# A change to a kernel

A Trainium2 kernel in raw Bass. Each change is traced through the code before it is run; then its result is given, and at the end why.

## The inputs

From the reference program:

~~~python
D_MODEL = 1024
BATCH = 1
SEQ = 512
DEPTH = 2
CHUNK = 64
N_META = 16
N_A_LAYERS = DEPTH // 2
N_B_LAYERS = DEPTH - N_A_LAYERS
D_RNN = 3 * D_MODEL // 2
N_LRU_BLOCKS = 16
LRU_BLOCK = D_RNN // N_LRU_BLOCKS
LRU_C = 8.0
CONV_A_WIDTH = 4
N_FOX_HEADS = 16
FOX_HEAD_DIM = D_MODEL // N_FOX_HEADS
Q_BLOCK = 128
D_FF = ((8 * D_MODEL // 3 + 255) // 256) * 256
CONV_F_WIDTH = 3
DN_ALPHA = (2 * DEPTH) ** 0.25
DN_BETA = (8 * DEPTH) ** -0.25
LN_EPS = 1e-5
SSD_D_INNER = D_MODEL
SSD_HEADDIM = 64
SSD_HEADS = SSD_D_INNER // SSD_HEADDIM
SSD_GROUPS = 2
SSD_STATE = 128
SSD_CONV = 5
SSD_CHUNK = 128
MLSTM_D = D_MODEL
MLSTM_HEADS = 8
MLSTM_HEADDIM = MLSTM_D // MLSTM_HEADS
MLSTM_CHUNK = 128
GLA_HEADS = 4
GLA_DK = D_MODEL // 2
GLA_DV = D_MODEL
GLA_HEAD_DK = GLA_DK // GLA_HEADS
GLA_HEAD_DV = GLA_DV // GLA_HEADS
GLA_RANK = 16
GLA_TAU = 16.0
GLA_CHUNK = 64
FFN_DIM = 11 * D_MODEL // 4
FFN_CONV = 3
NORM_EPS = 1e-6
SSD_XBC = SSD_D_INNER + 2 * SSD_GROUPS * SSD_STATE
def setup_inputs(seed=0):
    out = dict(first_inputs(seed))
    for name, value in second_inputs(seed + 1).items():
        if name != "x":
            out[name + "_2"] = value
    return out
def setup_inputs(seed=0):
    import zlib
    import numpy as np
    out = dict(_drawn_inputs(seed))
    spreads = {}
    factors = {'a_b_r': 25.186, 'a_b_i': 8.0, 'ab_ig_bias_2': 8.0}
    for name, (base, spread) in spreads.items():
        noise = np.random.default_rng([zlib.crc32(name.encode()), seed]).standard_normal(out[name].shape)
        drawn = base * np.exp(spread * noise) if base else spread * noise
        out[name] = jnp.asarray(drawn.astype(out[name].dtype))
    for name, factor in factors.items():
        out[name] = (out[name] * factor).astype(out[name].dtype)
    return out
~~~

## The kernel

This version passes the check below. Parts that the changes do not touch are left out, as marked.

~~~python
from contextlib import ExitStack
import concourse.bass as bass
from concourse import mybir
import numpy as np
F32 = mybir.dt.float32
ALU = mybir.AluOpType
ACT = mybir.ActivationFunctionType
AXX = mybir.AxisListType.X
ds = bass.ds
P = 128
D = 1024
KD = D // P
# ... lines 13 to 15 left out
T2 = SEQ
HALF = T1 // 2
# ... lines 18 to 20 left out
NF = DFF // P
SLOTS = 4
BUFS = 4
# ... lines 24 to 26 left out
UNITS = {}
# ... lines 28 to 31 left out
    UNITS[_name] = _u
    _u += _count
N_UNITS = _u
# ... lines 35 to 47 left out
BODIES, CHUNKS = {}, {}
CHUNK_LAST = []
# ... lines 50 to 52 left out
    BODIES[_name], CHUNKS[_name] = _b, len(CHUNK_LAST)
# ... lines 54 to 59 left out
class Chain:
    def __init__(self, eng, sem):
        self.eng, self.sem, self.n, self.at = eng, sem, 0, 0
# ... lines 63 to 69 left out
        self.at = i * per
    def end(self, trips):
        assert self.n - self.start == self.per, ("per", self.n - self.start)
        self.n += (trips - 1 + self.begin) * self.per
        self.at = 0
def build(nc, x_t, units, cols, gate_w2, out):
    ctx = ExitStack()
    with ctx:
# ... lines 78 to 81 left out
        X = sb("residual", [P, KD, T1])
        Z = sb("stream", [P, KD, T1])
        A = sb("acts", [P, NF, T1])
        W = sb("w_ring", [P, SLOTS, KD, P])
        PAR = sb("params", [P, N_COLS])
        ID = sb("identity", [P, P])
# ... lines 88 to 92 left out
        LOWER = sb("keep_l_ge_s", [P, P])
        UPPER = sb("keep_l_le_s", [P, P])
        NORM_MU = sb("norm_mu", [P, T1])
        NORM_R = sb("norm_r", [P, T1])
        SMALL = sb("small", [P, 192])
        SCR = sb("scratch", [P, 20200])
        PS = ctx.enter_context(nc.psum_tensor("psum", [P, 8, 512], F32))
        PSF = PS[:, :, :].rearrange("p b c -> p (b c)")
        SQ_AT = 0
        def scratch(at, *shape):
            n = int(np.prod(shape))
            v = SCR[:, at:at + n]
            if len(shape) == 2:
                v = v.rearrange("p (a b) -> p a b", a=shape[0])
            if len(shape) == 3:
                v = v.rearrange("p (a b c) -> p a b c", a=shape[0], b=shape[1])
            return v
        def ps_tile(bank, T, rows=P):
# ... lines 111 to 115 left out
        def col(name, k=0, rows=P):
            if isinstance(k, int):
                return PAR[0:rows, COLS[name] + k:COLS[name] + k + 1]
            return PAR[0:rows, ds(k + COLS[name], 1)]
        w_full = [sem(f"w_full{b}") for b in range(SLOTS)]
        w_started = sem("w_started")
        tile_full = sem("tile_full")
        tile_free = sem("tile_free")
# ... lines 124 to 135 left out
        def S(name):
            if name not in sems:
                sems[name] = sem(name)
            return sems[name]
# ... lines 140 to 167 left out
        def weight(q, n):
            return q_sb[:, 4 * q + n - 1, :, :]
        def kept(q, n, H):
            return q_st[:, 4 * q + n - 1, 0:H]
        def quad_bank(q, p, H):
            return PS[:, 3 * q + BANK_OF[p], 0:H]
        def product_done(i, b, p, q, before=0):
            return i * 14 + (14 * (b + 1 - before) + POS[p, q] + 1)
        def weight_ready(i, b, n, q):
            return i * 8 + (8 * b + 4 * q + n)
        def copy_done(i, b, n, q, before=0):
            return i * 8 + (8 * (b + 1 - before) + 2 * (n - 1) + q + 1)
        def add_done(i, b, what, q, before=0):
            return i * 6 + (6 * (b + 1 - before) + 2 * ("11", "22", "12").index(what) + q + 1)
        def moving_ready(chunk, n):
            return 4 * chunk + n
        def out_of(name):
            return {"lru": "lru_out", "fox": "fox_out", "mix": "mix_out", "gla": "gla_out"}.get(name, name)
        def z_ready(name, k):
            last = CHUNK_LAST[CHUNKS[out_of(name)] + {"lru": 1, "fox": 0, "mix": 1, "gla": 0}.get(name, 3)]
            return add_done(0, last - 1 + k // 4, "12", (k // 2) % 2)
        def slot_left(u):
            plain = 0
            for name, first in UNITS.items():
                end = min([x for x in UNITS.values() if x > first], default=N_UNITS)
                if name in BODIES and first <= u < end:
                    body, j = divmod(u - first, 4)
                    b, q = BODIES[name] + body, j // 2
                    if j % 2:
                        return [(q_product, product_done(0, b, 4, q)), (q_weight, weight_ready(0, b, 3, q))]
                    return [(q_product, product_done(0, b, 2, q)), (q_weight, weight_ready(0, b, 4, q))]
                if name == "fox_f" and first <= u < end:
                    return [(fx_product, fx_done(0, 6))]
# ... lines 201 to 212 stand in the diff
        block = ctx.enter_context(nc.Block())
# ... lines 214 to 220 stand in the diff
        TILES["end"] = n
        CH = [(P * q, P) for q in range(SEQ // P)] + [(SEQ, META)]
        STEPS = [(ch, hh) for ch in range(len(CH)) for hh in range(2)]
        NS = len(STEPS)
        FX_STEPS = KD * NS
        fx_q, fx_k = [scratch(1056 * q, 2, T1) for q in range(2)], [scratch(2112 + 1056 * q, 2, T1) for q in range(2)]
# ... lines 227 to 232 left out
        FX_GATES = (64, 0)
        FX_ORDER = (1, 2, 6, 7, 4, 5, 3)
        fx_product, fx_weight, fx_moving = S("fx_product"), S("fx_weight"), S("fx_moving")
        fx_kept, fx_added, fx_turned, fx_values, fx_gate = S("fx_kept"), S("fx_added"), S("fx_turned"), S("fx_values"), S("fx_gate")
        FX_PIECES = (((0, 1), (0, 2)), ((0, 6),), ((0, 7),), ((0, 4), (0, 5)), ((0, 3), (1, 1)), ((1, 2), (1, 6)), ((1, 7),),
                     ((1, 4), (1, 5)), ((1, 3),), ("turn",))
        def fx_done(Q, p):
            return 7 * Q + FX_ORDER.index(p) + 1
        def fx_summed(Q, what):
            return 3 * Q + ("11", "22", "12").index(what) + 1
# ... lines 243 to 256 left out
        def fox_pe(pe, unit, buffer_free, gemm, gemm_tokens, h):
            def product(i, q, p):
                Q = 2 * i + q
                slot = lambda row: unit(UNITS["fox"] + 4 * i, 0, 0, 2 * q + row)
                if p == 1:
                    if Q > 0:
                        pe.wait_ge(fx_kept, fx_state(Q - 1, 4))
# ... lines 264 to 266 left out
                    weights, moving = lambda k: W[:, s, k, :], lambda k: h(k)[:, 0:HALF]
                if p == 2:
                    if Q > 0:
                        pe.wait_ge(fx_added, fx_summed(Q - 1, "12"))
                    s = slot(0)
                    weights, moving = lambda k: W[:, s, 4 + k, :], lambda k: h(4 + k)[:, 0:HALF]
                if p == 6:
                    pe.wait_ge(fx_weight, 4 * Q + 2)
                    pe.wait_ge(fx_moving, 2)
                    pe.wait_ge(fx_kept, fx_state(Q, 1))
                    weights, moving = lambda k: weight(q, 2)[:, k, :], lambda k: fx_tb[:, 1, k, :]
                if p == 7:
                    pe.wait_ge(fx_weight, 4 * Q + 3)
                    pe.wait_ge(fx_moving, 3)
                    pe.wait_ge(fx_kept, fx_state(Q, 2))
                    weights, moving = lambda k: weight(q, 3)[:, k, :], lambda k: fx_tb[:, 2, k, :]
                if p == 4:
                    pe.wait_ge(fx_moving, 4)
                    pe.wait_ge(fx_kept, fx_state(Q, 3))
                    s = slot(1)
                    weights, moving = lambda k: W[:, s, 4 + k, :], lambda k: fx_tb[:, 3, k, :]
                if p == 5:
                    pe.wait_ge(fx_weight, 4 * Q + 1)
                    pe.wait_ge(fx_added, fx_summed(Q, "11"))
                    weights, moving = lambda k: weight(q, 1)[:, k, :], lambda k: fx_tb[:, 0, k, :]
                if p == 3:
                    pe.wait_ge(fx_weight, 4 * Q + 4)
                    pe.wait_ge(fx_added, fx_summed(Q, "22"))
                    weights, moving = lambda k: weight(q, 4)[:, k, :], lambda k: h(4 + k)[:, HALF:T1]
                for k in range(4):
                    if Q == 0 and p in (1, 2):
                        pe.wait_ge(*when("ffn0", "x", (k if p == 1 else 4 + k) + 1))
                    mm = nc.tensor.matmul(fx_bank(p), weights(k), moving(k), start=(p in (1, 2, 5) and k == 0), stop=(k == 3),
                                          skip_group_check=True)
                mm.then_inc(fx_product, 1)
            def turn_values(i):
                pe.wait_ge(fx_kept, fx_state(2 * i + 1, 4))
                pe.wait_ge(fx_added, fx_summed(2 * i + 1, "12"))
# ... lines 305 to 313 left out
            def scores(m):
                i, n, ch, hh, qs, qn, ke = fox_place(m)
                base = fox_scores_at(m)
                if n == 0:
                    pe.wait_ge(fx_kept, fx_state(2 * i, 4))
                    pe.wait_ge(fx_added, fx_summed(2 * i, "12"))
                    pe.wait_ge(S("fx_sel"), 2 * i + 2)
                freed = i * NS if n < 2 else m - 1 if n < 8 else m
                if freed > 0:
                    pe.wait_ge(S("fx_exp"), freed)
                apart(pe)
                for a, b in [(0, min(ke, 512))] + ([(512, ke)] if ke > 512 else []):
                    da = max(a, qs)
                    mm = nc.tensor.matmul(PSF[0:qn, base + a:base + b], fx_q[i % 2][:, hh, qs:ke], fx_k[i % 2][:, hh, a:b], start=True, stop=(da >= b))
                    if da < b:
                        mm = nc.tensor.matmul(PSF[0:qn, base + da:base + b], MASK_ID[0:qn, 0:qn], MASK_ADD[0:qn, da - qs:b - qs],
                                              start=False, stop=True)
                mm.then_inc(S("fx_s"), 1)
            def turn(m):
                i, n, ch, hh, qs, qn, ke = fox_place(m)
                pe.wait_ge(S("fx_share"), m + 1)
                if m >= 2:
                    pe.wait_ge(S("fx_pt"), m - 1)
                apart(pe)
                for kb in range(ch + 1):
                    ks, kn = CH[kb]
                    at = P * kb if kb < 4 else 16
                    mm = nc.tensor.transpose(PS[0:kn, m % 2, at:at + qn], fx_p[0:qn, m % 2, ks:ks + kn], ID[0:qn, 0:qn])
                mm.then_inc(S("fx_tr"), 1)
            def weigh(m):
                i, n, ch, hh, qs, qn, ke = fox_place(m)
                half = slice(64 * hh, 64 * hh + 64)
# ... lines 346 to 374 left out
        def fox_act(act, c, full):
            def keep(i, q, p):
                Q, scale = 2 * i + q, 1.0 if q else 0.125
                n = (1, 6, 7, 4).index(p) + 1
                act.wait_ge(fx_product, fx_done(Q, p))
                if p == 4 and q == 0:
                    for hh in range(2):
                        half = slice(64 * hh, 64 * hh + 64)
# ... lines 383 to 549 left out
        NC4 = T2 // P
# ... lines 551 to 563 left out
        sd_sel = SMALL[:, 120:136]
        SD_PICK = A[:, :, :].rearrange("p n t -> p (n t)")[0:48, 16 * T1:16 * T1 + 2048].rearrange("p (h c) -> p h c", h=16)
        row_g, row_m = (A[0:48, q, 0:T2] for q in (20, 21))
        MIXC = sb("mixer_columns", [P, 2, 4, 48])
        g_cols, fl_cols = (MIXC[:, q, :, :] for q in range(2))
# ... lines 569 to 572 left out
        ML_NEG_M = sb("mlstm_rows", [48, T2])
# ... lines 574 to 588 left out
            pe.wait_ge(tile_free, BUFS + TILES["ssd_pre"])
# ... lines 590 to 595 left out
                    mm = nc.tensor.matmul(PS[:, TILES["ssd_pre"] % 2, 64 * j:64 * j + 64], h(k)[:, P * j:P * j + P], W[:, s, k, 0:64],
                                          start=(k == 0), stop=(k == KD - 1))
# ... lines 598 to 600 left out
            def tile(name, t):
                buffer_free(name, 0, 0, t, 2)
                s = unit(UNITS[name], 0, 0, t)
                gemm((TILES[name] + t) % 2, [(s, 0, KD)], h, T2).then_inc(tile_full, 1)
# ... lines 605 to 614 left out
                tile("ssd_pre", 1 + t)
# ... lines 616 to 630 left out
            tile("ssd_pre", 4)
            tile("ssd", 0)
# ... lines 633 to 636 left out
            tile("ssd", 1)
# ... lines 638 to 646 left out
            tile("ssd", 2)
            turn_x(0)
            tile("ssd", 3)
# ... lines 650 to 655 left out
            tile("ssd", 4)
            turn_x(2)
            tile("ssd", 5)
            turn_x(3)
            tile("ssd", 6)
            turn_x(4)
            tile("ssd", 7)
# ... lines 663 to 668 left out
            tile("ssd", 8)
            turn_x(6)
            tile("ssd", 9)
# ... lines 672 to 696 left out
                    tile("ssd", 10 + n // 2)
            entering(11)
            def decay(hd):
                if hd == 0:
                    pe.wait_ge(S("sd_h"), 12)
                if hd == 1:
                    pe.wait_ge(S("sd_t"), 12)
                if hd >= 2:
                    pe.wait_ge(S("sd_fall"), hd - 1)
                for d in range(2):
                    r = slice(32 * d, 32 * d + 16)
                    mm = nc.tensor.matmul(PS[:, 2 + 2 * (hd % 2) + d, :], SD_PICK[r, hd, :], SD_ROWS[r, :], start=True, stop=True)
                mm.then_inc(S("sd_args"), 1)
# ... lines 710 to 748 left out
        def ssd_act(act, c, full):
# ... lines 750 to 752 left out
            a.activation(mx_raw, PS[:, TILES["ssd_pre"] % 2, 0:256], ACT.Copy).then_inc(tile_free, 1)
# ... lines 754 to 767 left out
                a.activation(A[:, 8 + k, 0:T2], PS[:, (TILES["ssd"] + 8 + k) % 2, :], ACT.Silu).then_inc(tile_free, 1)
# ... lines 769 to 804 left out
            def square(k):
                act.wait_ge(S("sd_out"), k + 1)
                a.activation(sd_sq[k], A[:, k, 0:T2], ACT.Square).then_inc(S("sd_sq"), 1)
            for hd in range(16):
# ... lines 809 to 811 left out
                for d in range(2):
                    for j in range(NC4):
                        at = T2 * d + P * j
# ... lines 815 to 839 left out
        def ssd_dve(dve, c, log1p_of_exp):
# ... lines 841 to 845 left out
            dve.wait_ge(tile_free, BUFS + TILES["ssd_pre"] + 1)
# ... lines 847 to 860 left out
            for q in range(12):
# ... lines 862 to 876 left out
                if q == 9:
# ... lines 878 to 881 left out
                    v.tensor_scalar(ML_NEG_M[0:40, :], row_m[0:40, :], -1.0, None, ALU.mult).then_inc(S("mx_m"), 1)
            dve.wait_ge(S("mx_mp"), 1)
            for d in range(2):
                own = slice(32 * d, 32 * d + 8)
                ins = v.tensor_tensor(fl_cols[:, :, own], quarters(PS[:, 5, 0:256])[:, :, own], mx_cs[:, :, 32 * d + 16:32 * d + 24], ALU.add)
            ins.then_inc(S("mx_fm"), 1)
            def weighted(n):
                g, step, d = SD_BLOCKS[n]
                j = from_chunk(step, d)
                if n % 6 == 0:
                    dve.wait_ge(S("sd_xtc"), 4 * (g + 1))
                if n >= 3:
                    dve.wait_ge(S("sd_s"), n - 2)
                v.tensor_tensor(by_head(sd_xw[:, n % 3, :]), by_head(sd_xt[:, j, T2 * g:T2 * g + T2]), heads_of(w_cols, j, d, g), ALU.mult).then_inc(S("sd_xw"), 1)
            def state(n):
# ... lines 897 to 907 left out
                v.tensor_tensor(now, now, psum, ALU.add).then_inc(S("sd_h"), 1)
# ... lines 909 to 922 left out
            def with_dt(p):
# ... lines 924 to 928 left out
                for d in range(2):
                    at = 32 * d + 2 * p
# ... lines 931 to 937 left out
            def output(p):
# ... lines 939 to 941 left out
                dve.wait_ge(tile_free, BUFS + TILES["ssd"] + 8 + p + 1)
                v.tensor_tensor(y, y, A[:, 8 + p, 0:T2], ALU.mult).then_inc(S("sd_out"), 1)
# ... lines 944 to 952 left out
        def ssd_norm(dve, c):
            v = nc.vector
            for g in range(2):
                dve.wait_ge(S("sd_std"), g + 1)
                c(v.reciprocal(sd_rms[:, g, :], sd_rms[:, g, :]))
                for k in range(4 * g, 4 * g + 4):
                    v.scalar_tensor_tensor(out=A[:, k, 0:T2], in0=A[:, k, 0:T2], scalar=col("ssd_norm", k), in1=sd_rms[:, g, :],
                                           op0=ALU.mult, op1=ALU.mult).then_inc(S("sd_norm"), 1)
        def ssd_pool(pool, c):
            g_ = nc.gpsimd
            pool.wait_ge(q_added, z_ready("ffn1", KD - 1))
            c(g_.tensor_tensor(sd_sel[0:48, :], ID[0:48, 0:16], ID[0:48, 32:48], ALU.add))
            g_.tensor_tensor(AFTER, UPPER[:, :], ID[:, :], ALU.subtract)
            g_.tensor_tensor(PRIOR, LOWER[:, :], ID[:, :], ALU.subtract)
            g_.tensor_copy(SD_PICK, sd_sel[0:48, :].rearrange("p (h o) -> p h o", o=1).to_broadcast([48, 16, P])).then_inc(S("sd_consts"), 1)
        ml_q, ml_k = scratch(0, T2), scratch(512, T2)
        ml_v, ml_o = scratch(1024, NC4, 130), scratch(1544, NC4, P)
        ml_m, ml_d, ml_h = scratch(2056, T2), scratch(2568, 2, NC4, T2), scratch(6664, NC4, P)
        ml_nd, ml_ad, ml_ss, ml_sq = scratch(7176, 2), scratch(7178, 2), scratch(7180, 4), scratch(7184, P)
        def mlstm_tile(pe, unit, buffer_free, gemm, gemm_tokens, h, i, j):
            buffer_free("mlstm", i, 4, j, 2)
            s = unit(UNITS["mlstm"], i, 4, j)
            bank = (TILES["mlstm"] + j) % 2
            if j % 4 < 2:
# ... lines 977 to 1007 stand in the diff
                        js = range(0, t + 1) if d == 0 else range(t, NC4)
                        for j in js:
# ... lines 1010 to 1083 stand in the diff
                    ins = v.tensor_scalar(ml_h[:, t, :], ml_h[:, t, :], ml_ss[:, t:t + 1], None, ALU.mult)
# ... lines 1085 to 1105 stand in the diff
        gl_q, gl_k, gl_v, gl_sr = scratch(0, T2), scratch(512, T2), scratch(1024, NC4, 256), scratch(2048, NC4, 256)
        gl_x, gl_ab, gl_bc = scratch(3072, 2, T2), scratch(4096, 2, T2), scratch(5120, 2, T2)
        gl_qi, gl_ki, gl_ke = scratch(6144, 2, T2), scratch(7168, 2, T2), scratch(8192, 2, T2)
        gl_kt, gl_dec, gl_st = scratch(9216, 2, NC4, P), scratch(10240, 2, NG), scratch(10256, 2, NG, 256)
        gl_att, gl_y, gl_sq, gl_ss = scratch(14352, 2, NC4, GC), scratch(14864, NC4, 256), scratch(15888, NC4, 256), scratch(16912, NC4)
        gl_reset, gl_lr, gl_ws = scratch(17424, 2, T2), scratch(18448, T2), scratch(19472, P)
# ... lines 1112 to 1118 left out
        def gla_pe(pe, unit, buffer_free, gemm, gemm_tokens, h):
            pe.wait_ge(tile_free, BUFS + TILES["gla_pre"])
            s = unit(UNITS["gla_pre"], 0, 0, 0)
            gemm(TILES["gla_pre"] % 2, [(s, 0, KD)], h, T2, 0, 48, ready=lambda k: when("glain", "x", k + 1)).then_inc(tile_full, 1)
            def tile(t):
                buffer_free("gla", 0, 0, t, 2)
                s = unit(UNITS["gla"], 0, 0, t)
                bank = (TILES["gla"] + t) % 2
                if t % 6 >= 2:
                    gemm_tokens(bank, s, h, [(0, P * q, P * q, P) for q in range(NC4)]).then_inc(tile_full, 1)
                else:
                    gemm(bank, [(s, 0, KD)], h, T2).then_inc(tile_full, 1)
# ... lines 1131 to 1147 left out
            for n in range(GLA_HEADS):
# ... lines 1149 to 1169 left out
                pe.wait_ge(tile_free, BUFS + TILES["gla"] + 6 * n + 4)
# ... lines 1171 to 1191 left out
        def gla_act(act, c, full):
# ... lines 1193 to 1195 left out
            a_.activation(gl_lr[0:48, :], PS[0:48, TILES["gla_pre"] % 2, :], ACT.Copy).then_inc(tile_free, 1)
            bank = lambda j: (TILES["gla"] + j) % 2
            def query_key(n):
                full("gla", 0, 0, 6 * n)
                a_.activation(gl_q, PS[:, bank(0), :], ACT.Copy, scale=float(P) ** -0.5).then_inc(tile_free, 1)
                full("gla", 0, 0, 6 * n + 1)
                a_.activation(gl_k, PS[:, bank(1), :], ACT.Copy).then_inc(tile_free, 1)
            def finish(n):
                for a in range(2):
                    act.wait_ge(S("gl_yt"), 2 * n + a + 1)
                    a_.activation(A[:, 2 * n + a, 0:T2], PS[:, 2 + a, :], ACT.Copy, scale=col("gla_norm", 2 * n + a)).then_inc(S("gl_out"), 1)
            query_key(0)
            for n in range(GLA_HEADS):
                act.wait_ge(S("gl_lg"), n + 1)
                for d in range(2):
                    a_.activation(gl_x[:, d, :], PS[:, 2 + d, :], ACT.Identity, bias=col("gate_b", n + 4 * d)).then_inc(S("gl_lx"), 1)
                for d in range(2):
                    act.wait_ge(S("gl_abs"), 2 * n + d + 1)
                    a_.activation(gl_ab[:, d, :], gl_ab[:, d, :], ACT.Exp, scale=-1.0).then_inc(S("gl_ex"), 1)
# ... lines 1215 to 1311 left out
        def _(pe):
            def unit(base, i, per, j):
                u = base + j
                slot = u % SLOTS
                if isinstance(i, int):
                    pe.wait_ge(w_full[slot], 16 * ((u + i * per) // SLOTS + 1))
                else:
                    pe.wait_ge(w_full[slot], i * (16 * (per // SLOTS)) + 16 * (u // SLOTS + 1))
                return slot
# ... lines 1321 to 1349 left out
            def quads(i, b, u0, h, T, chunk, src, ready=None):
                H = T // 2
# ... lines 1352 to 1462 left out
                        def blocks(bank):
                            for b, t, n in parts(T1):
                                for x, (q, k) in enumerate(pieces):
                                    mm = nc.tensor.matmul(PS[:, bank + b, 0:n], W[:, s, q, :], rc[:, k, t:t + n],
                                                          start=(x == 0), stop=(x == len(pieces) - 1))
                                    if o == 2 and b == 1 and x == 0:
                                        mm.then_inc(w_started, 1)
                            return mm
# ... lines 1471 to 1499 left out
        def _(act):
# ... lines 1501 to 1504 left out
            def full(name, i, per, j):
                act.wait_ge(tile_full, i * per + (TILES[name] + j + 1))
            def copies(i, b, T, states=(1, 2, 3)):
                H = T // 2
# ... lines 1509 to 1513 left out
            def down(name, b, T):
                H = T // 2
# ... lines 1516 to 1665 left out
            def moving(chunk, n, h, src, H, T):
                first, second = lambda a, z: src(0, h, a, z), lambda a, z: src(h, 2 * h, a, z)
                t = lambda m: combo(chunk, m, h)[:, :, 0:H]
                if n == 1:
                    if chunk >= 2:
                        dve.wait_ge(q_product, product_done(0, CHUNK_LAST[chunk - 2], 3, 1))
                    ins = v.tensor_tensor(t(1), first(H, T), first(0, H), ALU.subtract)
                if n == 2:
                    dve.wait_ge(q_moving, moving_ready(chunk, 1))
                    ins = v.tensor_tensor(t(2), second(H, T), t(1), ALU.subtract)
                if n == 3:
                    ins = v.tensor_tensor(t(3), second(H, T), first(H, T), ALU.subtract)
                if n == 4:
                    dve.wait_ge(q_moving, moving_ready(chunk, 2))
                    ins = v.tensor_tensor(t(4), second(0, H), t(2), ALU.subtract)
                ins.then_inc(q_moving, 1)
# ... lines 1682 to 1962 left out
    at = [0]
# ... lines 1964 to 2069 left out
        for what, at_, n in (("dt", 0, 16), ("fg", 16, 8), ("ig", 24, 8)):
# ... lines 2071 to 2093 left out
~~~

## The check

Each version is built for the chip and then run in the instruction-level simulator with its race detector on. The run must end, and the outputs must be finite and agree with the reference within bounds. A version can fail by a data race, a semaphore race, a deadlock, NaN or inf, wrong values, a read of memory that it has not written, or a refusal by the build. The simulator fills memory that was never written with NaN and refuses most reads of bytes that still belong to an earlier tile.

## Change 1, to the kernel above

~~~diff
--- before.py
+++ after.py
@@ -201,12 +201,19 @@
                 if name == "fox" and first <= u < end:
                     Q, j = divmod(u - first, 2)
                     return [(fx_product, fx_done(Q, 4 if j else 2)), (fx_weight, 4 * Q + (3 if j else 4))]
+                if name == "mlstm" and first + 3 <= u < end:
+                    i, j = divmod(u - first, 4)
+                    if i == 0:
+                        return [(ml_qk_product, 1)]
+                    if j < 2:
+                        return [(ml_qk_product, ml_qk_done(i - 1, 4 if j else 2)), (ml_qk_weight, 4 * (i - 1) + (3 if j else 4))]
+                    return [(ml_vo_product, ml_vo_done(i, 4 if j == 3 else 2)), (ml_vo_weight, VO_WEIGHT + 4 * i + (3 if j == 3 else 4))]
                 if first <= u < end:
                     following = [x for x, at in UNITS.items() if at == u + 1]
                     if following and following[0] in BODIES:
                         return [(q_product, product_done(0, BODIES[following[0]], 1, 0))]
                     return [(w_started, plain + u - first + 2)]
-                plain += 0 if name in BODIES or name == "fox" else end - first
+                plain += 0 if name in BODIES or name == "fox" else 4 if name == "mlstm" else end - first
         KS = {"lru_out": (8, 4), "fox_out": (8,), "mix_out": (8, 8), "gla_out": (8,)}
         for f in FFNS:
             KS[f] = (8, 8, 6)
@@ -214,7 +221,7 @@
         TILES = {}
         n = 0
         for name, count in [("lru", 48), ("lru_out", 0), ("ffn0", 0), ("fox_f", 1), ("fox", 0), ("fox_out", 0), ("ffn1", 0),
-                            ("ssd_pre", 5), ("ssd", 16), ("mlstm", 32), ("mix_out", 0), ("ffn2", 0),
+                            ("ssd_pre", 5), ("ssd", 16), ("mlstm", 4), ("mix_out", 0), ("ffn2", 0),
                             ("gla_pre", 1), ("gla", 24), ("gla_out", 0), ("ffn3", 0)]:
             TILES[name] = n
             n += count
@@ -977,31 +984,108 @@
                 gemm(bank, [(s, 0, KD)], h, T2).then_inc(tile_full, 1)
             else:
                 gemm_tokens(bank, s, h, [(0, P * q, P * q, P) for q in range(NC4)]).then_inc(tile_full, 1)
+        ML_H = T2 // 2
+        ML_ORDER = (1, 2, 6, 7, 4, 5, 3)
+        ml_qk_product, ml_qk_weight, ml_qk_kept, ml_qk_added = (S("ml_qk_" + x) for x in ("product", "weight", "kept", "added"))
+        ml_vo_product, ml_vo_weight, ml_vo_kept, ml_vo_added, ml_moving = fx_product, fx_weight, fx_kept, fx_added, fx_moving
+        VO_PRODUCT, VO_WEIGHT, VO_KEPT, VO_ADDED, MOVING = 7 * (2 * KD - 1), 4 * (2 * KD - 1), 4 * (2 * KD - 1), 3 * (2 * KD - 1), 4
+        ml_tb = scratch(9648, 4, 4, ML_H)
+        ML_SCALE = float(P) ** -0.5
+        def ml_qk_done(i, p):
+            return i * 7 + (ML_ORDER.index(p) + 1)
+        def ml_vo_done(i, p):
+            return i * 7 + (VO_PRODUCT + ML_ORDER.index(p) + 1)
+        def ml_qk_sum(i, what):
+            return i * 3 + (("11", "22", "12").index(what) + 1)
+        def ml_vo_sum(i, what):
+            return i * 3 + (VO_ADDED + ("11", "22", "12").index(what) + 1)
+        def ml_bank(first, p):
+            return PS[:, first + (p in (2, 5, 3)), 0:ML_H]
         def mlstm_pe(pe, unit, buffer_free, gemm, gemm_tokens, h):
             tile = lambda i, j: mlstm_tile(pe, unit, buffer_free, gemm, gemm_tokens, h, i, j)
-            def head(i, more):
+            def operands(p, q, row):
+                if p == 1:
+                    s = row(0)
+                    return lambda k: W[:, s, k, :], lambda k: h(k)[:, 0:ML_H]
+                if p == 2:
+                    s = row(0)
+                    return lambda k: W[:, s, 4 + k, :], lambda k: h(4 + k)[:, 0:ML_H]
+                if p == 4:
+                    s = row(1)
+                    return lambda k: W[:, s, 4 + k, :], lambda k: ml_tb[:, 3, k, :]
+                if p == 3:
+                    return lambda k: weight(q, 4)[:, k, :], lambda k: h(4 + k)[:, ML_H:T2]
+                n = {5: 1, 6: 2, 7: 3}[p]
+                return lambda k: weight(q, n)[:, k, :], lambda k: ml_tb[:, n - 1, k, :]
+            def query_key(i, p):
+                if p == 1:
+                    pe.wait_ge(S("ml_arg"), i * 8 + 8)
+                if p == 6:
+                    pe.wait_ge(ml_qk_weight, i * 4 + 2)
+                    pe.wait_ge(ml_moving, MOVING + 2)
+                    pe.wait_ge(ml_qk_kept, i * 4 + 1)
+                if p == 7:
+                    pe.wait_ge(ml_qk_weight, i * 4 + 3)
+                    pe.wait_ge(ml_moving, MOVING + 3)
+                    pe.wait_ge(ml_qk_kept, i * 4 + 2)
+                if p == 4:
+                    pe.wait_ge(ml_moving, MOVING + 4)
+                    pe.wait_ge(ml_qk_kept, i * 4 + 3)
+                if p == 5:
+                    pe.wait_ge(ml_qk_weight, i * 4 + 1)
+                    pe.wait_ge(ml_qk_added, ml_qk_sum(i, "11"))
+                if p == 3:
+                    pe.wait_ge(ml_qk_weight, i * 4 + 4)
+                    pe.wait_ge(ml_qk_added, ml_qk_sum(i, "22"))
+                weights, moving = operands(p, 0, lambda r: unit(UNITS["mlstm"], i, 4, 4 + r))
+                for k in range(4):
+                    mm = nc.tensor.matmul(ml_bank(2, p), weights(k), moving(k), start=(p in (1, 2, 5) and k == 0), stop=(k == 3),
+                                          skip_group_check=True)
+                mm.then_inc(ml_qk_product, 1)
+            def values_gate(i, p):
+                if p == 1:
+                    pe.wait_ge(ml_vo_kept, i * 4 + VO_KEPT)
+                if p == 2:
+                    pe.wait_ge(ml_vo_added, i * 3 + VO_ADDED)
+                if p == 6:
+                    pe.wait_ge(ml_vo_weight, i * 4 + (VO_WEIGHT + 2))
+                    pe.wait_ge(ml_vo_kept, i * 4 + (VO_KEPT + 1))
+                if p == 7:
+                    pe.wait_ge(ml_vo_weight, i * 4 + (VO_WEIGHT + 3))
+                    pe.wait_ge(ml_vo_kept, i * 4 + (VO_KEPT + 2))
+                if p == 4:
+                    pe.wait_ge(ml_vo_kept, i * 4 + (VO_KEPT + 3))
+                if p == 5:
+                    pe.wait_ge(ml_vo_weight, i * 4 + (VO_WEIGHT + 1))
+                    pe.wait_ge(ml_vo_added, ml_vo_sum(i, "11"))
+                if p == 3:
+                    pe.wait_ge(ml_vo_weight, i * 4 + (VO_WEIGHT + 4))
+                    pe.wait_ge(ml_vo_added, ml_vo_sum(i, "22"))
+                weights, moving = operands(p, 1, lambda r: unit(UNITS["mlstm"], i, 4, 2 + r))
+                for t in range(2):
+                    for k in range(4):
+                        mm = nc.tensor.matmul(ml_bank(0, p)[:, P * t:P * t + P], moving(k)[:, P * t:P * t + P], weights(k),
+                                              start=(p in (1, 2, 5) and t == 0 and k == 0), stop=(k == 3), skip_group_check=True)
+                mm.then_inc(ml_vo_product, 1)
+            def turn(i):
+                pe.wait_ge(S("ml_hn"), i)
+                for t in range(NC4):
+                    mm = nc.tensor.transpose(PS[:, 6, P * t:P * t + P], ml_h[:, t, :], ID[:, :])
+                mm.then_inc(S("ml_ot"), 1)
+            def head(i, first, last):
                 pe.wait_ge(S("ml_rm"), i + 1)
-                pe.wait_ge(S("ml_out"), i + 1)
+                if not first:
+                    pe.wait_ge(ml_qk_kept, i * 4)
+                    pe.wait_ge(ml_qk_added, i * 3)
                 apart(pe)
                 for d in range(2):
                     mm = nc.tensor.matmul(PS[:, 2 + d, :], ONES[32 * d:32 * d + 8, :], ml_m[32 * d:32 * d + 8, :], start=True, stop=True)
                 mm.then_inc(S("ml_bcast"), 1)
-                tile(i, 2)
-                pe.wait_ge(tile_free, i * 4 + (BUFS + TILES["mlstm"] + 2))
                 def scores(j):
                     if j >= 2:
                         pe.wait_ge(S("ml_w"), i * 8 + 2 * (j - 1))
                     nc.tensor.matmul(PS[:, 4 + j % 2, :], ml_k[:, P * j:P * j + P], ml_q, start=True, stop=True).then_inc(S("ml_s"), 1)
-                scores(0)
-                scores(1)
-                tile(i, 3)
-                scores(2)
-                scores(3)
-                if more:
-                    tile(i, 4)
-                pe.wait_ge(S("ml_w"), i * 8 + 8)
-                pe.wait_ge(tile_free, i * 4 + (BUFS + TILES["mlstm"] + 4))
-                for t in range(NC4):
+                def weighted(t):
                     if t >= 2:
                         pe.wait_ge(S("ml_h"), i * 4 + (t - 1))
                     for d in range(2):
@@ -1010,74 +1094,207 @@
                             mm = nc.tensor.matmul(PS[:, 6 + t % 2, 256 * d:256 * d + 129], ml_d[:, d, j, P * t:P * t + P], ml_v[:, j, 0:129],
                                                   start=(j == js[0]), stop=(j == js[-1]))
                     mm.then_inc(S("ml_num"), 1)
-                if more:
-                    tile(i, 5)
-                pe.wait_ge(S("ml_hn"), i + 1)
-                for t in range(NC4):
-                    mm = nc.tensor.transpose(PS[:, 2, P * t:P * t + P], ml_h[:, t, :], ID[:, :])
-                mm.then_inc(S("ml_ot"), 1)
-            with pe.Fori(0, 7) as i:
-                head(i, True)
-            head(7, False)
+                if first:
+                    tile(i, 2)
+                    pe.wait_ge(tile_free, BUFS + TILES["mlstm"] + 2)
+                    scores(0)
+                    scores(1)
+                    tile(i, 3)
+                    scores(2)
+                    scores(3)
+                    query_key(i, 1)
+                    query_key(i, 2)
+                    query_key(i, 6)
+                    pe.wait_ge(tile_free, BUFS + TILES["mlstm"] + 4)
+                else:
+                    values_gate(i, 1)
+                    values_gate(i, 2)
+                    turn(i)
+                    scores(0)
+                    scores(1)
+                    values_gate(i, 6)
+                    scores(2)
+                    values_gate(i, 7)
+                    scores(3)
+                    values_gate(i, 4)
+                    if not last:
+                        query_key(i, 1)
+                    values_gate(i, 5)
+                    if not last:
+                        query_key(i, 2)
+                    values_gate(i, 3)
+                    if not last:
+                        query_key(i, 6)
+                    pe.wait_ge(ml_vo_added, i * 3 + (VO_ADDED + 3))
+                pe.wait_ge(S("ml_w"), i * 8 + 8)
+                pe.wait_ge(S("ml_out"), i + 1)
+                weighted(0)
+                if not last:
+                    query_key(i, 7)
+                weighted(1)
+                if not last:
+                    query_key(i, 4)
+                    query_key(i, 5)
+                weighted(2)
+                if not last:
+                    query_key(i, 3)
+                weighted(3)
+            head(0, True, False)
+            with pe.Fori(1, 7) as i:
+                head(i, False, False)
+            head(7, False, True)
+            turn(8)
             pe.wait_ge(S("ml_out"), 8 + 1)
             pe.wait_ge(S("sd_norm"), 8)
         def mlstm_act(act, c, full):
             a = nc.scalar
             act.wait_ge(S("ml_ones"), 1)
-            with act.Fori(0, 8) as i:
-                bank = lambda j: (TILES["mlstm"] + j) % 2
-                full("mlstm", i, 4, 0)
-                a.activation(ml_q, PS[:, bank(0), :], ACT.Copy).then_inc(tile_free, 1)
-                full("mlstm", i, 4, 1)
-                a.activation(ml_k, PS[:, bank(1), :], ACT.Copy, scale=float(P) ** -0.5).then_inc(tile_free, 1)
-                for q in range(8):
+            bank = lambda j: (TILES["mlstm"] + j) % 2
+            def keep_qk(i, p, first):
+                act.wait_ge(ml_qk_product, ml_qk_done(i, p))
+                if p == 4:
+                    a.activation(ml_k[:, 0:ML_H], ml_bank(2, p), ACT.Copy, scale=ML_SCALE).then_inc(ml_qk_kept, 1)
+                    return
+                if not first:
+                    act.wait_ge(ml_qk_added, ml_qk_sum(i - 1, {1: "11", 6: "12", 7: "22"}[p]))
+                a.activation(kept(0, ML_ORDER.index(p) + 1 if p == 1 else ML_ORDER.index(p), ML_H), ml_bank(2, p), ACT.Copy,
+                             scale=ML_SCALE if p == 7 else 1.0).then_inc(ml_qk_kept, 1)
+            def keep_vo(i, p):
+                act.wait_ge(ml_vo_product, ml_vo_done(i, p))
+                if p == 4:
+                    a.activation(ml_o[:, 0:2, :], ml_bank(0, p).rearrange("p (j c) -> p j c", j=2), ACT.Copy).then_inc(ml_vo_kept, 1)
+                    return
+                act.wait_ge(ml_vo_added, ml_vo_sum(i - 1, {1: "11", 6: "12", 7: "22"}[p]))
+                a.activation(kept(1, ML_ORDER.index(p) + 1 if p == 1 else ML_ORDER.index(p), ML_H), ml_bank(0, p), ACT.Copy).then_inc(ml_vo_kept, 1)
+            def out(i):
+                act.wait_ge(S("ml_ot"), i)
+                a.activation(A[:, i + 7, 0:T2], PS[:, 6, :], ACT.Copy, scale=col("mlstm_norm", i - 1)).then_inc(S("ml_out"), 1)
+            def head(i, first, last):
+                def decay(q):
                     j, d = divmod(q, 2)
                     lo, hi = rng(d, j)
                     act.wait_ge(S("ml_arg"), i * 8 + (q + 1))
                     a.activation(ml_d[:, d, j, lo:hi], ml_d[:, d, j, lo:hi], ACT.Exp).then_inc(S("ml_exp"), 1)
-                full("mlstm", i, 4, 2)
-                a.activation(ml_v[:, :, 0:P], PS[:, bank(2), :].rearrange("p (j c) -> p j c", j=4), ACT.Copy).then_inc(tile_free, 1)
-                full("mlstm", i, 4, 3)
-                a.activation(ml_o, PS[:, bank(3), :].rearrange("p (j c) -> p j c", j=4), ACT.Sigmoid).then_inc(tile_free, 1)
-                for t in range(NC4):
+                def square(t):
                     act.wait_ge(S("ml_h"), i * 4 + (t + 1))
                     a.activation(ml_sq, ml_h[:, t, :], ACT.Square, accum_out=ml_ss[:, t:t + 1]).then_inc(S("ml_sum"), 1)
                     act.wait_ge(S("ml_sum"), i * 4 + (t + 1))
+                if first:
+                    full("mlstm", 0, 4, 0)
+                    a.activation(ml_q, PS[:, bank(0), :], ACT.Copy).then_inc(tile_free, 1)
+                    full("mlstm", 0, 4, 1)
+                    a.activation(ml_k, PS[:, bank(1), :], ACT.Copy, scale=ML_SCALE).then_inc(tile_free, 1)
+                    for q in range(8):
+                        decay(q)
+                    full("mlstm", 0, 4, 2)
+                    a.activation(ml_v[:, :, 0:P], PS[:, bank(2), :].rearrange("p (j c) -> p j c", j=4), ACT.Copy).then_inc(tile_free, 1)
+                    full("mlstm", 0, 4, 3)
+                    a.activation(ml_o, PS[:, bank(3), :].rearrange("p (j c) -> p j c", j=4), ACT.Sigmoid).then_inc(tile_free, 1)
+                    keep_qk(i, 1, first)
+                else:
+                    for q in range(4):
+                        decay(q)
+                    keep_vo(i, 1)
+                    for q in range(4, 8):
+                        decay(q)
+                    out(i)
+                    keep_vo(i, 6)
+                    keep_vo(i, 7)
+                    keep_vo(i, 4)
+                    if not last:
+                        keep_qk(i, 1, first)
+                    act.wait_ge(ml_vo_added, ml_vo_sum(i, "22"))
+                    act.wait_ge(ml_vo_kept, i * 4 + (VO_KEPT + 4))
+                    a.activation(ml_o, ml_o, ACT.Sigmoid).then_inc(S("ml_gate"), 1)
+                if not last:
+                    keep_qk(i, 6, first)
+                square(0)
+                if not last:
+                    keep_qk(i, 7, first)
+                square(1)
+                if not last:
+                    keep_qk(i, 4, first)
+                square(2)
+                square(3)
                 a.activation(ml_ss, ml_ss, ACT.Sqrt, bias=SMALL[:, 181:182], scale=1.0 / P).then_inc(S("ml_std"), 1)
-                act.wait_ge(S("ml_ot"), i + 1)
-                a.activation(A[:, i + 8, 0:T2], PS[:, 2, :], ACT.Copy, scale=col("mlstm_norm", i)).then_inc(S("ml_out"), 1)
+            head(0, True, False)
+            with act.Fori(1, 7) as i:
+                head(i, False, False)
+            head(7, False, True)
+            out(8)
         def mlstm_dve(dve, c):
             v = nc.vector
             v.memset(ml_v[:, :, P:P + 1], 1.0).then_inc(S("ml_ones"), 1)
-            def head(i, first):
+            def moving_blocks():
+                lower, upper = lambda a, z: Z[:, 0:4, a:z], lambda a, z: Z[:, 4:8, a:z]
+                v.tensor_tensor(ml_tb[:, 0], lower(ML_H, T2), lower(0, ML_H), ALU.subtract).then_inc(ml_moving, 1)
+                dve.wait_ge(ml_moving, MOVING + 1)
+                v.tensor_tensor(ml_tb[:, 1], upper(ML_H, T2), ml_tb[:, 0], ALU.subtract).then_inc(ml_moving, 1)
+                v.tensor_tensor(ml_tb[:, 2], upper(ML_H, T2), lower(ML_H, T2), ALU.subtract).then_inc(ml_moving, 1)
+                dve.wait_ge(ml_moving, MOVING + 3)
+                v.tensor_tensor(ml_tb[:, 3], upper(0, ML_H), ml_tb[:, 1], ALU.subtract).then_inc(ml_moving, 1)
+            def add_qk(i, p):
+                n, at = {2: (1, 0), 5: (3, ML_H), 3: (2, ML_H)}[p]
+                dve.wait_ge(ml_qk_product, ml_qk_done(i, p))
+                dve.wait_ge(ml_qk_kept, i * 4 + n)
+                if p == 5:
+                    v.scalar_tensor_tensor(out=ml_k[:, at:at + ML_H], in0=ml_bank(2, p), scalar=ML_SCALE, in1=kept(0, n, ML_H),
+                                           op0=ALU.mult, op1=ALU.add).then_inc(ml_qk_added, 1)
+                else:
+                    v.tensor_tensor(ml_q[:, at:at + ML_H], kept(0, n, ML_H), ml_bank(2, p), ALU.add).then_inc(ml_qk_added, 1)
+            def add_vo(i, p):
+                n, at = {2: (1, 0), 5: (3, 2), 3: (2, 2)}[p]
+                dve.wait_ge(ml_vo_product, ml_vo_done(i, p))
+                dve.wait_ge(ml_vo_kept, i * 4 + (VO_KEPT + n))
+                blocks = lambda ap: ap.rearrange("p (j c) -> p j c", j=2)
+                v.tensor_tensor((ml_o if p == 5 else ml_v)[:, at:at + 2, 0:P], blocks(kept(1, n, ML_H)), blocks(ml_bank(0, p)),
+                                ALU.add).then_inc(ml_vo_added, 1)
+            def head(i, first, last):
                 for q in range(8):
                     j, d = divmod(q, 2)
                     lo, hi = rng(d, j)
                     if q == 0:
                         dve.wait_ge(S("ml_bcast"), i + 1 + 1)
-                    v.tensor_scalar(ml_d[:, d, j, lo:hi], PS[:, 2 + d, lo:hi], g_cols[:, j, ds(i + 32 * d, 1)], 0.0,
+                    v.tensor_scalar(ml_d[:, d, j, lo:hi], PS[:, 2 + d, lo:hi],
+                                    g_cols[:, j, i + 32 * d:i + 32 * d + 1] if isinstance(i, int) else g_cols[:, j, ds(i + 32 * d, 1)], 0.0,
                                     ALU.add, ALU.min).then_inc(S("ml_arg"), 1)
                 if first:
                     ssd_norm(dve, c)
+                else:
+                    add_vo(i, 2)
                 for q in range(8):
                     j, d = divmod(q, 2)
                     lo, hi = rng(d, j)
                     dve.wait_ge(S("ml_mask"), i * 8 + (q + 1))
                     dve.wait_ge(S("ml_s"), i * 4 + (j + 1))
                     v.tensor_tensor(ml_d[:, d, j, lo:hi], ml_d[:, d, j, lo:hi], PS[:, 4 + j % 2, lo:hi], ALU.mult).then_inc(S("ml_w"), 1)
+                if first:
+                    moving_blocks()
+                else:
+                    add_vo(i, 5)
+                if not last:
+                    add_qk(i, 2)
+                if not first:
+                    add_vo(i, 3)
+                    dve.wait_ge(S("ml_gate"), i)
                 for t in range(NC4):
                     bank = 6 + t % 2
                     dve.wait_ge(S("ml_num"), i * 4 + (t + 1))
                     den = [PS[:, bank, 256 * d + P:256 * d + P + 1] for d in range(2)]
                     c(v.tensor_scalar(ml_nd, PS[:, bank, P:P + 257:256], -1.0, None, ALU.mult))
                     for d in range(2):
-                        c(v.scalar_tensor_tensor(out=ml_ad[:, d:d + 1], in0=ml_nd[:, d:d + 1], scalar=fl_cols[:, t, ds(i + 32 * d, 1)],
+                        fl = fl_cols[:, t, i + 32 * d:i + 32 * d + 1] if isinstance(i, int) else fl_cols[:, t, ds(i + 32 * d, 1)]
+                        c(v.scalar_tensor_tensor(out=ml_ad[:, d:d + 1], in0=ml_nd[:, d:d + 1], scalar=fl,
                                                  in1=den[d], op0=ALU.max, op1=ALU.max))
                     c(v.reciprocal(ml_ad, ml_ad))
                     c(v.tensor_scalar(ml_h[:, t, :], PS[:, bank, 0:P], ml_ad[:, 0:1], None, ALU.mult))
                     c(v.scalar_tensor_tensor(out=ml_h[:, t, :], in0=PS[:, bank, 256:256 + P], scalar=ml_ad[:, 1:2], in1=ml_h[:, t, :],
                                              op0=ALU.mult, op1=ALU.add))
                     v.tensor_tensor(ml_h[:, t, :], ml_h[:, t, :], ml_o[:, t, :], ALU.mult).then_inc(S("ml_h"), 1)
+                    if t == 1 and not last:
+                        add_qk(i, 5)
+                    if t == 2 and not last:
+                        add_qk(i, 3)
                 dve.wait_ge(S("ml_std"), i + 1)
                 c(v.reciprocal(ml_ss, ml_ss))
                 for t in range(NC4):
@@ -1085,21 +1302,51 @@
                     if t < NC4 - 1:
                         c(ins)
                 ins.then_inc(S("ml_hn"), 1)
-            head(0, True)
-            with dve.Fori(1, 8) as i:
+            head(0, True, False)
+            with dve.Fori(1, 7) as i:
                 c.loop(i, 4 * (1 + 2 + 1 + 2) + 1 + 3, begin=1)
-                head(i, False)
-            c.end(7)
+                head(i, False, False)
+            c.end(6)
+            head(7, False, True)
         def mlstm_pool(pool, c):
+            g = nc.gpsimd
             pool.wait_ge(S("sd_out"), 8)
-            with pool.Fori(0, 8) as i:
-                pool.wait_ge(S("ml_bcast"), i + 1)
-                nc.gpsimd.tensor_tensor(ml_m[0:40, :], ML_NEG_M[0:40, :], sd_sel[0:40, ds(i, 1)].to_broadcast([40, T2]), ALU.mult).then_inc(S("ml_rm"), 1)
+            def row_maxima(i, before):
+                pool.wait_ge(S("ml_bcast"), before)
+                sel = sd_sel[0:40, i:i + 1] if isinstance(i, int) else sd_sel[0:40, ds(i, 1)]
+                g.tensor_tensor(ml_m[0:40, :], ML_NEG_M[0:40, :], sel.to_broadcast([40, T2]), ALU.mult).then_inc(S("ml_rm"), 1)
+            def weights(i, q, product, done, base):
+                slots = []
+                for r in range(2):
+                    u = UNITS["mlstm"] + 4 + 2 * q + r
+                    slots.append(u % SLOTS)
+                    pool.wait_ge(w_full[u % SLOTS], i * 16 + 16 * (u // SLOTS + 1))
+                if done is not None:
+                    pool.wait_ge(product, done)
+                counter = (ml_qk_weight, ml_vo_weight)[q]
+                row = lambda r, half: W[:, slots[r], 4 * half:4 * half + 4, :]
+                g.tensor_tensor(weight(q, 1), row(1, 0), row(1, 1), ALU.add).then_inc(counter, 1)
+                pool.wait_ge(counter, base + 1)
+                g.tensor_tensor(weight(q, 2), weight(q, 1), row(0, 0), ALU.subtract).then_inc(counter, 1)
+                g.tensor_tensor(weight(q, 3), row(0, 0), row(1, 0), ALU.subtract).then_inc(counter, 1)
+                pool.wait_ge(counter, base + 2)
+                g.tensor_tensor(weight(q, 4), row(0, 1), weight(q, 2), ALU.subtract).then_inc(counter, 1)
+            def head(i, first, last):
                 for q in range(8):
                     j, d = divmod(q, 2)
                     pool.wait_ge(S("ml_exp"), i * 8 + (q + 1))
                     own = ml_d[:, d, j, P * j:P * j + P]
-                    nc.gpsimd.tensor_tensor(own, own, (LOWER, UPPER)[d][:, :], ALU.mult).then_inc(S("ml_mask"), 1)
+                    g.tensor_tensor(own, own, (LOWER, UPPER)[d][:, :], ALU.mult).then_inc(S("ml_mask"), 1)
+                if not last:
+                    row_maxima(i + 1, i + 2)
+                    weights(i, 0, ml_qk_product, None if first else i * 7, i * 4)
+                    weights(i, 1, ml_vo_product, i * 7 + (VO_PRODUCT + 7), i * 4 + (VO_WEIGHT + 4))
+            row_maxima(0, 1)
+            head(0, True, False)
+            with pool.Fori(1, 7) as i:
+                head(i, False, False)
+            head(7, False, True)
+            pool.wait_ge(ml_vo_product, ml_vo_done(7, 3))
         GC = 64
         NG = T2 // GC
         GLA_HEADS = 4
~~~

### Trace

1. The diff, hunk by hunk.
   - `slot_left`: new release rule for mlstm units from first+3 on. `plain` counts 4 for mlstm.
   - `TILES`: mlstm goes from 32 tiles to 4.
   - PE: heads 1 to 7 get q/k and v/o by seven half-size products, in banks 2/3 (`query_key`) and 0/1 (`values_gate`). The transpose moves from bank 2 to bank 6, one head later. The wait on `ml_out` moves.
   - ACT: `keep_qk`, `keep_vo`, a late `out(i)`, and a sigmoid in place counted by `ml_gate`.
   - DVE: `moving_blocks` into `ml_tb` (scratch 9648 to 13744), `add_qk`, `add_vo`.
   - Pool: `row_maxima` one head ahead, plus `weights`.

2. Is the algebra complete? Bank +0 holds p1, then 6, 7 and 4 accumulate (`start` only for 1, 2, 5). Bank +1 holds p2 alone, then p5 with `start`, then p3 added to it. The three sums are p1+p2, (p1+6+7)+p5 and (p1+6)+p5+p3. `kept` slots: p1 gives 1, p6 gives 2, p7 gives 3. `add_qk` uses {2: 1, 5: 3, 3: 2}, which matches.
   For q/k, row 0 is q and row 1 is k. p7 is kept with `ML_SCALE`, p5 is multiplied by it, and p4 is copied with it, so both halves of `ml_k` are scaled and neither half of `ml_q` is. For v/o, p2 and p3 fill `ml_v`, while p4 and p5 fill `ml_o`. Consistent.

3. Do the written-bits hold in `values_gate`? For p1, only t=0, k=0 has `start`, which clears the whole bank's bits. The t=1 columns 128 to 255 then find clear bits and overwrite at k=0, and add for k=1 to 3. The Trainium skill's PSUM page gives exactly this: `first_mm` clears the 2 KiB bank on the quadrants written, and a matmul without it overwrites where the bit is clear. p6, 7, 4 and 3 find bits set and add. Sound.

4. Are the shared fox counters based right? Fox does 16 values of Q, giving 7·16=112 products, 64 weights, 64 keeps, 48 sums and 4 moving. For head 1, `ml_vo_done(1, 1)` = 7+105+0+1 = 113. `VO_WEIGHT+4+1` = 65, `VO_KEPT+4+1` = 65, `VO_ADDED+3+1` = 49, `MOVING+1` = 5. Each is one past fox's end. Pool in head 0 waits `0*7 + (105+7)` = 112, already met, and in head i waits for p3 of head i.

5. Ring units. Unit first+2 leaves at `plain+4`, raised inside tile 3. Unit first+3 leaves at `ml_qk_product` 1, issued after tile 3; the skill's TensorE page says MATMULs complete in program order. For head 1's q unit, readers are p1, p2 and Pool's weights 2, 3, 4; the rule asks p2 and weight 4. For k: Pool's weights 1 and 3 and p4, and the rule asks p4 and weight 3. v and o follow the same split. Every reader and every `w_full` waiter is covered. Tiles 70 to 73 free 4 times, so gla_pre's wait at `BUFS`+74 is reachable, and the shift of 28 keeps bank parity.

6. Deadlock, head 0. PE does tiles 2, 3 and scores 0 to 3, then products 1 and 2 (after `ml_arg` 8), then p6 after weight 2, moving 6 and keep 1. Pool reaches weights after eight masks and `ml_bcast` ≥ 2, which PE raised earlier (1+1). DVE reaches `moving_blocks` after all eight `ml_w`, which need Pool's masks and scores already issued. ACT reaches `keep_qk(0, 1)` after both tile copies. p4 needs keep 3, which follows `square(0)`, which needs weighted(0), issued before. p3 needs sum "22", placed after t=1, and weighted(1) precedes it. Progress holds.

7. Middle head i=3. PE: `ml_rm` ≥ 4 (Pool raised it in head 2), `ml_qk_kept` ≥ 12, `ml_qk_added` ≥ 9, broadcast, values 1 and 2, turn at `ml_hn` ≥ 3. ACT does decay 0 to 3, keep 1, decay 4 to 7, `out(3)`, keeps 6, 7, 4. DVE does args, `add_vo` 2, eight `ml_w`, `add_vo` 5, `add_qk` 2, `add_vo` 3, `ml_gate` ≥ 3. Values 3 needs sum "22", which needs `ml_w` through 32 and therefore scores(3), issued earlier. `add_qk(3, 2)` precedes `add_vo(3, 3)` and needs `query_key` 1 and 2, both issued before values 3, and ACT's keep placed before its `ml_gate` wait on "22" only. No cycle. Head 7 skips every `query_key` side together.

8. Overwrites. `ml_q` is rewritten after product p2, issued behind scores(3). `ml_v` is rewritten after vo p2 of the next head, behind weighted(3). `ml_o` is rewritten by ACT after p4, behind turn's `ml_hn` wait, so DVE's last gate read is done. `ml_h` is rewritten only after weighted(0), which follows turn and waits `ml_out` ≥ i+1, so bank 6 is also read out. Bank 6's t=2 readers are behind `ml_hn`. Sigmoid waits both halves of `ml_o`. These close.

9. DVE and Pool dependencies on their own queues. `ml_tb[:, 1]` waits 5, and `ml_tb[:, 3]` waits 7, which covers block 1. Pool's weight 2 waits base+1 and weight 4 waits base+2. `c` calls per head are 4·6+1+3 = 28, as declared; `end(6)` fits `Fori(1, 7)`, then head 7 runs static. `add_*` use no chain and read one PSUM input each; Pool touches only SBUF.

10. The removed wait. The old head began with `pe.wait_ge(S("ml_out"), i + 1)` also for i=0, so one increment comes from unseen code. Now head 0 writes banks 2/3 after `ml_rm` alone; `ml_out` ≥ 1 is asked only at weighted(0). Would an SSD read of bank 2 or 3 still be open? `ml_rm` follows `sd_out` 8 and `ml_bcast` 1, whose first increment is unseen too. The banks of the SSD norm sums are in lines left out. No printed line shows a reader there, so this stays an open risk.

11. Scratch. `ml_tb` starts past `ml_sq`'s end at 7312. Whether SSD buffers, `q_sb` or `q_st` lie in these columns is in lines left out. `moving_blocks` runs after `ssd_norm` on DVE, which helps; Pool's `weights(0, 0)` does not wait for `ssd_norm`. The end is guarded: Pool waits `ml_vo_done(7, 3)` and PE waits `ml_out` 9.

12. Weighing. Counts, bits, ring releases and the order across engines all close in the trace, though in part on increments in lines left out, such as fox's. The riskiest new access with a printed close is turn's write of bank 6 before weighted(0), closed by `pe.wait_ge(S("ml_out"), i + 1)`. What remains is step 10, and the scratch columns of step 11: a data race is possible in head 0 if the unseen first `ml_out` increment guarded banks 2/3, and it is not shown. The forecast is a pass, with a data race as the likeliest alternative.

Verdict before the run: it passes the check (chance of passing: 66 in 100).

### Result

The version passed the check. It also gave the right result on a Trainium2 chip.

## Why change 1 passed

A near version failed with a data race:

~~~text
RaceCondition: Single-core race (core 0)
READ(scratch) without proper synchronization with prior op WRITE(scratch) which is DVE instruction #1569, but this READ is only synchronized with DVE instructions through #1568.
Prior Instruction I-17009 : DVE TensorTensor out=[dt.float32@scratch_set+10672:[[20200, 128], [1, 1024]]] in=[dt.float32@stream_set+2368:[[4224, 128], [528, 4], [1, 256]], dt.float32@scratch_set+9648:[[20200, 128], [1, 1024]]] op=AluOpType.subtract  update:S[fx_moving]+=5
[cut]
~~~

From that version to this one:

~~~diff
--- before.py
+++ after.py
@@ -1228,10 +1228,10 @@
             def moving_blocks():
                 lower, upper = lambda a, z: Z[:, 0:4, a:z], lambda a, z: Z[:, 4:8, a:z]
-                v.tensor_tensor(ml_tb[:, 0], lower(ML_H, T2), lower(0, ML_H), ALU.subtract).then_inc(ml_moving, MOVING + 1)
+                v.tensor_tensor(ml_tb[:, 0], lower(ML_H, T2), lower(0, ML_H), ALU.subtract).then_inc(ml_moving, 1)
                 dve.wait_ge(ml_moving, MOVING + 1)
-                v.tensor_tensor(ml_tb[:, 1], upper(ML_H, T2), ml_tb[:, 0], ALU.subtract).then_inc(ml_moving, MOVING + 1)
-                v.tensor_tensor(ml_tb[:, 2], upper(ML_H, T2), lower(ML_H, T2), ALU.subtract).then_inc(ml_moving, MOVING + 1)
+                v.tensor_tensor(ml_tb[:, 1], upper(ML_H, T2), ml_tb[:, 0], ALU.subtract).then_inc(ml_moving, 1)
+                v.tensor_tensor(ml_tb[:, 2], upper(ML_H, T2), lower(ML_H, T2), ALU.subtract).then_inc(ml_moving, 1)
                 dve.wait_ge(ml_moving, MOVING + 3)
-                v.tensor_tensor(ml_tb[:, 3], upper(0, ML_H), ml_tb[:, 1], ALU.subtract).then_inc(ml_moving, MOVING + 1)
+                v.tensor_tensor(ml_tb[:, 3], upper(0, ML_H), ml_tb[:, 1], ALU.subtract).then_inc(ml_moving, 1)
             def add_qk(i, p):
                 n, at = {2: (1, 0), 5: (3, ML_H), 3: (2, ML_H)}[p]
@@ -1347,4 +1347,5 @@
                 head(i, False, False)
             head(7, False, True)
+            pool.wait_ge(ml_vo_product, ml_vo_done(7, 3))
         GC = 64
         NG = T2 // GC
~~~

The fragile place is `moving_blocks`. It reuses `fx_moving`, which stands at `MOVING` = 4 after the fox part. Each subtract adds 1, giving 5, 6, 7, 8, so `dve.wait_ge(ml_moving, MOVING + 3)` is met only once blocks 0, 1 and 2 have completed. The PE waits of 6, 7 and 8 likewise name blocks 1, 2 and 3.

The near version added `MOVING + 1` = 5 each time: 9, 14, 19, 24. Block 0 alone then met the waits for 5, 6, 7 and 8. The message prints the writer: output at scratch 10672 = 9648 + 1024, which is `ml_tb[:, 1]`, with `update:S[fx_moving]+=5`. Its reader is not printed. Two places read those bytes behind too weak a wait: the fourth subtract, `upper(0, ML_H), ml_tb[:, 1]`, and the matmuls of PE's product 6 in `query_key`. "Only synchronized ... through #1568" fits a wait that block 0 satisfied. The reader is likely the fourth subtract or product 6; the same wrong increment exposes both. The other line that differs, Pool's last `pool.wait_ge(ml_vo_product, ml_vo_done(7, 3))`, has no part in this message.

The deciding rule, that a wait must be met only once its producer has completed, comes from code and message. The Trainium skill's VectorE page adds that DRAIN does not make a same-engine read-after-write safe, so queue order could not rescue the fourth subtract.

The trace in hindsight. Step 9 decided it: "`ml_tb[:, 1]` waits 5, and `ml_tb[:, 3]` waits 7, which covers block 1"; from 4, seven needs all three increments. Step 6's "moving 6" does the same for product 6. Step 4 supplies that base of 4, with the producing fox lines left out. 

Steps 10 and 11 rested on left-out lines, the first `ml_out` increment and the owners of the `ml_tb` columns. The simulator pass settles both doubts for the detector: no race on banks 2 and 3 in head 0, and none on the `ml_tb` columns of scratch. For the chip there is one correct result.

To carry over. When a counter already advanced by earlier code is reused, check that the base is added to the wait values and that each increment stays at the step that the waits count, here 1. Count from the base which producers each wait really needs, same-engine reads on VectorE included.
